# A change to a kernel

A Trainium2 kernel in raw Bass. Each change is traced through the code before it is run; then its result is given, and at the end why.

## The inputs

From the reference program:

~~~python
D_MODEL = 1024
BATCH = 1
SEQ = 512
DEPTH = 1
HEAD_DIM = D_MODEL // 16
RET_HEADS = 8
NSA_HEADS = 8
NSA_KV_GROUPS = 2
HEADS_PER_GROUP = NSA_HEADS // NSA_KV_GROUPS
RET_WIDTH = RET_HEADS * HEAD_DIM
NSA_WIDTH = NSA_HEADS * HEAD_DIM
MIX_WIDTH = RET_WIDTH + NSA_WIDTH
KV_WIDTH = NSA_KV_GROUPS * HEAD_DIM
RET_CHUNK = 128
RET_ROPE_BASE = 10000.0
NSA_ROPE_BASE = 500000.0
ROPE_DIM = HEAD_DIM // 4
CMP_BLOCK = 32
CMP_STRIDE = 16
CMP_HIDDEN = 256
SLC_BLOCK = 64
SLC_TOPK = 16
WINDOW = 512
NSA_QBLK = 64
NEG = -1e30
BIG = 1e9
EPS = 1e-6
SPLITS = (RET_WIDTH, RET_WIDTH, RET_WIDTH, RET_WIDTH, NSA_WIDTH, 6 * KV_WIDTH, 3 * NSA_HEADS, NSA_WIDTH)
PROJ_WIDTH = sum(SPLITS)
MLA_HEADS = 8
QK_NOPE = 64
QK_ROPE = 32
QK_HEAD = QK_NOPE + QK_ROPE
V_HEAD = 64
Q_LORA = 256
KV_LORA = 128
ROPE_THETA = 10000.0
Q_BLOCK = 128
RWKV_HEADS = 8
RWKV_HEAD = 64
RWKV_DIM = RWKV_HEADS * RWKV_HEAD
DECAY_LORA = 64
AAA_LORA = 64
GATE_LORA = 128
GN_EPS = 64e-5
PEER_HEADS = 8
TOPK = 16
def setup_inputs(seed=0):
    out = dict(first_inputs(seed))
    for name, value in second_inputs(seed + 1).items():
        if name != "x":
            out[name + "_2"] = value
    return out
def setup_inputs(seed=0):
    import zlib
    import numpy as np
    out = dict(_drawn_inputs(seed))
    spreads = {}
    factors = {'g_post': 3.475,
     'cmp_pe_k': 8.0,
     'cmp_w1_k': 3.345,
     'cmp_w2_k': 3.394,
     'cmp_pe_v': 8.0,
     'norm_mix_2': 5.172,
     'q_a_norm_2': 64.0,
     'w_uq_2': 19.383,
     'kv_a_norm_2': 64.0,
     'q_norm_2': 64.0,
     'k_norm_2': 64.0,
     'w_decay_up_2': 64.0,
     'w_aaa_up_2': 3.54,
     'aaa_base_2': 5.076,
     'k_k_2': 64.0,
     'k_a_2': 7.406,
     'r_k_2': 4.053,
     'ln_x_w_2': 64.0,
     'ln_x_b_2': 200.0,
     'norm_ffn_2': 37.6,
     'w_ukv_2': 4.844,
     'w_o_mla_2': 4.837,
     'decay_base_2': 8.0,
     'w_query_2': 8.0,
     'sub_keys1_2': 8.0,
     'sub_keys2_2': 8.0,
     'expert_down_2': 8.0,
     'expert_up_2': 8.0}
    for name, (base, spread) in spreads.items():
        noise = np.random.default_rng([zlib.crc32(name.encode()), seed]).standard_normal(out[name].shape)
        drawn = base * np.exp(spread * noise) if base else spread * noise
        out[name] = __import__('jax').numpy.asarray(drawn.astype(out[name].dtype))
    for name, factor in factors.items():
        out[name] = (out[name] * factor).astype(out[name].dtype)
    return out
~~~

## The kernel

This version passes the check below. Parts that the changes do not touch are left out, as marked.

~~~python
from contextlib import ExitStack
from dataclasses import dataclass
import numpy as np
import concourse.bass as bass
from concourse import mybir
F32 = mybir.dt.float32
F32R = mybir.dt.float32r
BF16 = mybir.dt.bfloat16
I32 = mybir.dt.int32
U32 = mybir.dt.uint32
ALU = mybir.AluOpType
ACT = mybir.ActivationFunctionType
AXX = mybir.AxisListType.X
ADD, SUB, MUL, MAX, MIN, EQ, POW = (ALU.add, ALU.subtract, ALU.mult, ALU.max, ALU.min, ALU.is_equal, ALU.pow)
P = 128
NT = 4
D = 1024
NJ = 8
H = 8
# ... lines 20 to 76 left out
    def then_inc(self, sem, n):
        return self
# ... lines 79 to 82 left out
        self.sem, self.step, self.n, self.total, self.values = sem, step, 0, 0, {}
        Sig.every.append(self)
    def up(self, *key):
        self.n += self.step
        self.values[key] = self.n
        return self.sem, self.step
    def __call__(self, *key):
        if Eng.counting and key not in self.values:
            return None
        return (self, self.values[key])
    def now(self):
        return (self, self.n)
# ... lines 95 to 100 left out
    def wait_ge(self, *values):
        for v in values:
            if v is None:
                continue
            s, n = v
            n = s.total if n is None else n
            if self.e is not None and self.seen.get(id(s), 0) < n:
                self.seen[id(s)] = n
                self.e.wait_ge(s.sem, n)
    def mark(self, name):
        self.marks[name] = [s.now() for s in self.sigs]
    def at(self, name):
        return self.marks.get(name, ()) if Eng.counting else self.marks[name]
# ... lines 114 to 124 left out
    def take(self, *key, at=None):
        if self.order is not None:
            prev = self.before.get(key)
        else:
            if at is None:
                at = self.turns[self.n] if self.turns else self.n % len(self.views)
                self.n += 1
            assert key not in self.used, key
            self.used.add(key)
            self.of[key] = at
            prev = self.held.get(at)
            self.held[at] = key
        if prev is None:
            return ()
        return self.back.get(prev, ()) if Eng.counting else self.back[prev]
    def __call__(self, *key):
        return self.views[self.of.get(key, 0) if Eng.counting else self.of[key]]
    def give(self, key, *values):
        self.back[key] = values
class Space:
    def __init__(self, ap, base, size):
        self.ap, self.at, self.end = ap, base, base + size
    def get(self, *shape):
        n = int(np.prod(shape))
        assert self.at + n <= self.end, (self.at, n, self.end)
        v = self.ap[:, self.at:self.at + n]
        self.at += n
        if len(shape) == 1:
            return v
        names = "abcd"[:len(shape)]
        return v.rearrange(f"p ({' '.join(names)}) -> p {' '.join(names)}",
                           **{names[k]: shape[k] for k in range(len(shape))})
    def rest(self):
        return Space(self.ap, self.at, self.end - self.at)
def bx(ap, axis, shape):
    return ap.unsqueeze(axis).to_broadcast(list(shape))
def tt(E, out_, a, b, op):
    return E.e.tensor_tensor(out_, a, b, op) if E.e else SKIP
def ts(E, out_, a, s1, s2, op0, op1=None):
    if not E.e:
        return SKIP
    return E.e.tensor_scalar(out_, a, s1, s2, op0, op1) if op1 is not None else E.e.tensor_scalar(out_, a, s1, None, op0)
def stt(E, out_, a, s, b, op0, op1):
    return E.e.scalar_tensor_tensor(out=out_, in0=a, scalar=s, in1=b, op0=op0, op1=op1) if E.e else SKIP
def red(E, out_, a, op, negate=None):
    return E.e.tensor_reduce(out_, a, AXX, op, negate=negate) if E.e else SKIP
def act(E, out_, a, f, **kw):
    return E.e.activation(out_, a, f, **kw) if E.e else SKIP
def cps(E, out_, a):
    return E.e.activation(out_, a, ACT.Copy) if E.e else SKIP
# ... lines 175 to 180 left out
def mm(E, out_, l, r, start, stop):
    return E.e.matmul(out_, l, r, start=start, stop=stop) if E.e else SKIP
# ... lines 183 to 190 left out
def step(stream, n=1):
    for _ in range(n):
        next(stream, None)
def drain(stream):
    for _ in stream:
        pass
def tr(E, out_, in_, ident):
    n = in_.shape[0]
    return E.e.transpose(out_, in_, ident[0:n, 0:n]) if E.e else SKIP
def halves(v, n, m, parts=P):
    return v[0:parts, 0:n * m].rearrange("p (a b) -> p a b", a=n)
def h3(ap):
    return ap.rearrange("p (h d) -> p h d", h=H)
def v4(ap):
    return ap.rearrange("p (a b) -> p a b", a=4)
def build(nc, A, out):
# ... lines 207 to 209 left out
    with ctx:
        T, V, S, G, Q = [Eng() for _ in range(5)]
        ALL = (T, V, S, G)
# ... lines 213 to 220 left out
        def meet(E, name):
            E.mark(name)
            meet_marked(E, name)
# ... lines 224 to 234 left out
        with nc.sbuf_tensor("low", [P, nlow], F32) as low, nc.sbuf_tensor("high", [P, nph], F32) as high:
# ... lines 236 to 241 left out
        C = {}
# ... lines 243 to 246 left out
        ident = C["ident"]
# ... lines 248 to 266 left out
        banks = [ctx.enter_context(nc.psum_tensor(f"ps{i}", [P, 512], F32))[:, :] for i in range(8)]
        ps, po = Slots(banks[0:6]), Slots(banks[6:8])
# ... lines 269 to 301 left out
        MOD = [("col", "w_ada", w, 0, half, 8 * w) for w in range(2) for half in range(2)]
# ... lines 303 to 308 left out
        def q_mod(m):
            _, src, w, _, half, _ = MOD[m]
# ... lines 311 to 521 left out
        rk = ph.get(NT, 512)
# ... lines 523 to 529 left out
        st = ph.get(64)
# ... lines 531 to 538 left out
        def tok(t):
            return slice(t * P, (t + 1) * P)
# ... lines 541 to 553 left out
            b = ps("turn", w, t)
# ... lines 555 to 559 left out
            cps(S, turned(w)[:, :, tok(t)], v4(ps("turn", w, t))).then_inc(*act1.up("turn", w, t))
            ps.give(("turn", w, t), act1.now())
        def v_rope(w, t):
            s, u = halves(ps(w, t), H, 64), h3(tmps(w, t))
            dst = h3(rots("rq", t) if w == "rq" else rk[:, t, :])
# ... lines 565 to 573 left out
        def g_rope(w, t):
            u = h3(tmps(w, t))
            dst = h3(rots("rq", t) if w == "rq" else rk[:, t, :])
# ... lines 577 to 604 left out
                rows, b = slice(64 * e, 64 * e + 64), ps("rs", t, e)
# ... lines 606 to 631 left out
                tt(V, v4(PTr[:, e, :]), v4(ps("rs", t, e)), dec, MUL).then_inc(*dve1.up("decayed", t, e))
# ... lines 633 to 699 left out
        def s_kv(t):
# ... lines 701 to 704 left out
            for kind in range(3):
                src = a[:, kind * 128:(kind + 1) * 128].rearrange("p (g d) -> p g d", g=2)
# ... lines 707 to 710 left out
            src = b[:, 0:128].rearrange("p (g d) -> p g d", g=2)
# ... lines 712 to 725 left out
        def g_kv(t):
            ca, sa = trig[:, 5 + t, 0, 16:24], trig[:, 5 + t, 1, 16:24]
            g_rope_part(pool1, tmps, ("ks", t), kvd[:, 2], 4, 8, ca, sa, act1("kv", t))
            g_rope_part(pool1, tmps, ("kw", t), kvd[:, 3], 4, 8, ca, sa, act1("kv", t))
        def pe_mix1():
            for w in ("rq", "rk"):
                for t in range(NT):
                    pe_proj(w, t)
                    yield
                    for x in ([t - 1] if t else []) + ([t] if t == NT - 1 else []):
                        src = rots("rq", x) if w == "rq" else rk[:, x, :]
# ... lines 737 to 880 left out
        def v_compress():
            V.wait_ge(d_cw.end())
            for x in range(2):
                for g in range(2):
                    for aa in range(2):
                        src = kc2[x][:, g, 1 + 16 * aa:1 + 16 * aa + 512].rearrange(
# ... lines 887 to 921 left out
        class Attn:
# ... lines 923 to 928 left out
                b = ps("S", self.sp, i)
# ... lines 930 to 951 left out
                red(V, it.nmx, ps("S", self.sp, i)[:, 0:n], MAX, negate=True).then_inc(*self.sv.up("max", i))
# ... lines 953 to 961 left out
                act(S, self.ring[i % 3][0][:, 0:n], ps("S", self.sp, i)[:, 0:n], ACT.Exp, bias=it.nmx, scale=it.scale,
                    accum_out=it.sum).then_inc(*self.sa.up("exp", i))
# ... lines 964 to 985 left out
            def turn(self, E, i):
# ... lines 987 to 1109 left out
        def nothing(*_):
# ... lines 1111 to 1235 left out
        mla_end = m2.at
# ... lines 1237 to 1254 left out
                    x = mm(T, ps("ps", i)[:, 0:n], hT[:, j, tok(t)], w[:, j, :], j == 0, j == NJ - 1)
# ... lines 1256 to 1264 left out
                cps(S, pst[:, i % 2, 0:n], ps("ps", i)[:, 0:n]).then_inc(*act4.up("ps", i))
# ... lines 1266 to 1286 left out
        def attend(E, done=nothing):
# ... lines 1288 to 1455 left out
        pe5, dve5, act5, pool5 = four("rwkv")
        peg, actg = steps(T, "pe_gate"), steps(S, "act_gate")
        d_c2, d_row, d_y = arrival("c2"), arrival("rows2"), arrival("y")
        d_mix = [arrival("mx0"), arrival("mx1")]
        d_gt = [arrival("gt0"), arrival("gt1")]
        top = Space(high[:, :], mla_end, nph - mla_end)
        r2 = Space(high[:, :], NT * 512, mla_end - NT * 512)
# ... lines 1463 to 1473 left out
        for nm, n in ROWS:
            row_of.append(rows2[:, o:o + n])
            o += n
        mu, dbase, abase, kkw, kaw, rkw, lnw, lnb = row_of
        pp = top.get(RW)
# ... lines 1479 to 1485 stand in the diff
        y_ = r2.get(512)
        X1 = r2.get(4, 2, P)
        BK = r2.get(4, 2, P)
        MM = r2.get(2, 4, 4, 64)
        Xb = [r2.get(4, 64) for _ in range(2)]
        XTb = [r2.get(4, 64) for _ in range(2)]
        T1b = [r2.get(4, 64) for _ in range(2)]
        AMb = [r2.get(4, 64) for _ in range(2)]
        BV, U, SA = [r2.get(512) for _ in range(3)]
        WT = r2.get(2, 4, 64)
# ... lines 1496 to 1502 stand in the diff
        def r_k_v(t):
            pr = prs[t % 2]
            return pr[:, 0:512], pr[:, 512:1024], pr[:, 1024:1536]
# ... lines 1506 to 1509 left out
            q_weights(("up",), (lambda s: s[0:64, 0:512], A["w_decay_up_2"]), (lambda s: s[64:128, 0:512], A["w_aaa_up_2"]),
                      (lambda s: s[:, 512:1024], A["w_gate_up_2"]), at=UP_SLOT)
        def sp_mix_load(t):
# ... lines 1513 to 1519 stand in the diff
            dma(Q, prs[t % 2], psd[t * P:(t + 1) * P, :]).then_inc(*d_mix[t % 2].up(t))
        def v_shift1(t):
            pr = prs[t % 2]
            V.wait_ge(d_mix[t % 2](t))
            tt(V, pr, pr, pp, SUB).then_inc(*dve5.up("sh1", t))
        def v_shift2(t):
            pr = prs[t % 2]
            V.wait_ge(dve5("sh1", t), d_row.end())
            tt(V, pr, pr, mu, MUL).then_inc(*dve5.up("sh2", t))
        def v_shift3(t):
            pr = prs[t % 2]
            V.wait_ge(dve5("sh2", t))
            tt(V, pr, pr, pp, ADD).then_inc(*dve5.up("p", t))
        def s_low(t):
            pr = prs[t % 2]
            S.wait_ge(dve5("p", t))
            act(S, pr[:, 1536:1600], pr[:, 1536:1600], ACT.Tanh).then_inc(*act5.up())
            act(S, pr[:, 1664:1792], pr[:, 1664:1792], ACT.Tanh, scale=0.5).then_inc(*act5.up("low", t))
        def v_low(t):
            gd = prs[t % 2][:, 1664:1792]
            V.wait_ge(act5("low", t))
            ts(V, gd, gd, 0.5, 0.5, MUL, ADD).then_inc(*dve5.up("low", t))
        def pe_lowT(t):
# ... lines 1543 to 1547 left out
        def v_lowT(t):
            V.wait_ge(pe5("lo", t))
            if t:
                V.wait_ge(pe5("up", t - 1))
            cp(V, loT, halves(ps("lo", t), 2, P)).then_inc(*dve5.up("loT", t))
            ps.give(("lo", t), dve5.now())
        def pe_up(t):
# ... lines 1555 to 1557 left out
            mm(T, ps("up", t, 0), loT[0:64, 0], wup[0:64, 0:512], True, True).then_inc(*pe5.up())
            mm(T, ps("up", t, 1), loT[64:128, 0], wup[64:128, 0:512], True, True).then_inc(*pe5.up())
            mm(T, ps("up", t, 2), loT[:, 1], wup[:, 512:1024], True, True).then_inc(*pe5.up("up", t))
        def v_up(t):
            V.wait_ge(pe5("up", t), d_row.end())
            tt(V, L, ps("up", t, 0), dbase, ADD).then_inc(*dve5.up())
            ps.give(("up", t, 0), dve5.now())
            tt(V, a_, ps("up", t, 1), abase, ADD).then_inc(*dve5.up("up", t))
            ps.give(("up", t, 1), dve5.now())
        def s_up(t):
            S.wait_ge(pe5("up", t))
            if t >= 2:
                S.wait_ge(dve5("end", t - 2))
            cps(S, gs[t % 2], ps("up", t, 2)).then_inc(*act5.up("g", t))
            ps.give(("up", t, 2), act5.now())
# ... lines 1573 to 1595 stand in the diff
            rs = rst[:, 32 * (t % 2):32 * (t % 2) + 32]
            V.wait_ge(dve5("y", t))
            red(V, rs[:, 16:24], h3(y_), ADD).then_inc(*dve5.up())
            V.wait_ge(dve5.now())
            ts(V, rs[:, 16:24], rs[:, 16:24], -1.0 / 64, None, MUL).then_inc(*dve5.up())
            V.wait_ge(dve5.now())
            tt(V, h3(y_), h3(y_), bx(rs[:, 16:24], 2, (P, H, 64)), ADD).then_inc(*dve5.up("centred", t))
        def g_mean(t):
            G.wait_ge(dve5("centred", t))
            tt(G, e3, y_, y_, MUL).then_inc(*pool5.up("ysq", t))
        def g_bonus(t):
            sb8 = rst[:, 32 * (t % 2) + 8:32 * (t % 2) + 16]
            G.wait_ge(dve5("bonus", t))
            if t:
                G.wait_ge(dve5("end", t - 1))
            tt(G, h3(bon), h3(r_k_v(t)[2]), bx(sb8, 2, (P, H, 64)), MUL).then_inc(*pool5.up("bonus", t))
        def v_var(t):
            rs = rst[:, 32 * (t % 2):32 * (t % 2) + 32]
            V.wait_ge(pool5("ysq", t))
            red(V, rs[:, 24:32], h3(e3), ADD).then_inc(*dve5.up())
            V.wait_ge(dve5.now())
            ts(V, rs[:, 24:32], rs[:, 24:32], 1.0 / 64, 64e-5, MUL, ADD).then_inc(*dve5.up("yms", t))
            V.wait_ge(pool5("yr", t))
            tt(V, h3(y_), h3(y_), bx(rs[:, 24:32], 2, (P, H, 64)), MUL).then_inc(*dve5.up())
            V.wait_ge(dve5.now())
            tt(V, y_, y_, lnw, MUL).then_inc(*dve5.up("lnw", t))
        def g_var(t):
            rs = rst[:, 32 * (t % 2):32 * (t % 2) + 32]
            G.wait_ge(dve5("yms", t))
            tt(G, rs[:, 24:32], rs[:, 24:32], nhalf[:, 0:8], POW).then_inc(*pool5.up("yr", t))
        def v_end(t):
            V.wait_ge(dve5("lnw", t))
            tt(V, y_, y_, lnb, ADD).then_inc(*dve5.up())
            V.wait_ge(dve5.now(), pool5("bonus", t))
            tt(V, y_, y_, bon, ADD).then_inc(*dve5.up())
            V.wait_ge(dve5.now(), act5("g", t))
            tt(V, y_, y_, gs[t % 2], MUL).then_inc(*dve5.up("end", t))
# ... lines 1633 to 1645 stand in the diff
            second(t - 1)
# ... lines 1647 to 1666 stand in the diff
            for n in range(4):
                w = jn(W.views[GATE_SLOT[n % 2]])
                for t in range(NT):
                    T.wait_ge(loaded("gate", n), *po.take("gate", n, t))
                    for j in range(NJ):
                        i = mm(T, po("gate", n, t), hT[:, j, tok(t)], w[:, j, :], j == 0, j == NJ - 1)
# ... lines 1673 to 1678 left out
        def act_gates():
            for n in range(4):
                for t in range(NT):
# ... lines 1682 to 1687 left out
                    act(S, wup[:, 1024 + 512 * k:1536 + 512 * k], po("gate", n, t), ACT.Tanh, scale=0.5).then_inc(*actg.up(n, t))
# ... lines 1689 to 1706 left out
        CH = (slice(0, 64), slice(64, 128))
        def col4(p):
            return slice(p * 64, p * 64 + 64)
        def v64(b):
            return b[:, 0:256].rearrange("p (a b) -> p a b", a=4)
        def state_ready(t, c):
# ... lines 1713 to 1718 stand in the diff
            for i, _ in enumerate(attend(T)):
                step(side, FIRST_AT.count(i))
                step(gates)
            for _ in mla.flush(T, nothing):
# ... lines 1723 to 1746 stand in the diff
                    for p in (2 * half_, 2 * half_ + 1):
                        for kind in range(2):
                            for c in range(2):
                                for e in range(2):
                                    o = (p % 2) * 256 + kind * 128
                                    i = mm(T, ps("mm", t, half_, e)[CH[c], o:o + 128].rearrange("p (a b) -> p a b", a=2),
                                           BK[CH[e], p, kind, CH[c]], X1[CH[e], p, :, CH[c]], True, True)
                    i.then_inc(*pe5.up("mm", t, half_))
                for e in range(2):
                    T.wait_ge(*ps.take("ab", t, e))
                for p in range(4):
                    for c in range(2):
# ... lines 1759 to 1765 stand in the diff
                        T.wait_ge(pool5("am", t, l, e), dve5("X", t, l - 1, e), *ps.take("t1", t, l, e))
                        for p in range(4):
                            for ch in CH:
                                i = mm(T, ps("t1", t, l, e)[ch, col4(p)], AMb[e][ch, p], Xb[e][ch, p], True, True)
                        i.then_inc(*pe5.up("t1", t, l, e))
                    for e in range(2):
                        if l < 5:
                            T.wait_ge(*ps.take("xa", t, l, e))
                        T.wait_ge(act5("t1", t, l, e), pool5("XT0", t, e), *ps.take("xb", t, l, e))
                        if l < 5:
                            for p in range(4):
                                for ch in CH:
                                    mm(T, ps("xa", t, l, e)[ch, col4(p)], XTb[e][ch, p], T1b[e][ch, p], True, True)
                        for p in range(4):
                            for ch in CH:
# ... lines 1781 to 1833 stand in the diff
            W.give(("up",), peg.now(), d_gt[0].end(), d_gt[1].end())
            meet_marked(T, "rwkv")
        def dve_rwkv():
            side = first_tile(V)
            for i, _ in enumerate(attend(V, v_omla)):
                step(side, FIRST_AT.count(i))
            for _ in mla.flush(V, v_omla):
# ... lines 1841 to 1877 stand in the diff
                    for e in range(2):
                        tt(V, MM[:, e, 2 * half_:2 * half_ + 2].rearrange("p a b c -> p a (b c)"),
                           halves(ps("mm", t, half_, e), 2, 256), mk, MUL).then_inc(*dve5.up("mm", t, half_, e))
                        ps.give(("mm", t, half_, e), dve5.now())
                V.wait_ge(pe5("ab", t))
                for e in range(2):
                    tt(V, Xb[e], v64(ps("ab", t, e)), bx(K2["m1"], 1, (P, 4, 64)), MUL).then_inc(*dve5.up("X0", t, e))
                    ps.give(("ab", t, e), dve5.now())
# ... lines 1886 to 1891 stand in the diff
                        if l < 5:
                            tt(V, Xb[e], Xb[e], v64(ps("xa", t, l, e)), ADD).then_inc(*dve5.up())
                            ps.give(("xa", t, l, e), dve5.now())
                        V.wait_ge(pool5("XT0", t, e))
# ... lines 1896 to 1920 stand in the diff
            v_mean(NT - 1)
            v_var(NT - 1)
            v_end(NT - 1)
            meet(V, "rwkv")
            v_split_low(0)
            low_block(V, 0)
        def act_rwkv():
            gates = act_gates()
            side = first_tile(S)
            for i, _ in enumerate(attend(S)):
                step(side, FIRST_AT.count(i))
                step(gates)
            for _ in mla.flush(S, nothing):
# ... lines 1934 to 1957 stand in the diff
                        S.wait_ge(pe5("t1", t, l, e))
                        cps(S, T1b[e], v64(ps("t1", t, l, e))).then_inc(*act5.up("t1", t, l, e))
                        ps.give(("t1", t, l, e), act5.now())
                    step(between)
                S.wait_ge(pe5("bv", t))
                cps(S, BV, ps("bv", t)).then_inc(*act5.up("bv", t))
# ... lines 1964 to 1986 stand in the diff
            step(gates, 8)
            meet_marked(S, "rwkv")
            s_block(0)
            drain(gates)
        def pool_rwkv():
            side = first_tile(G)
            for i, _ in enumerate(attend(G)):
                step(side, FIRST_AT.count(i))
            for _ in mla.flush(G, nothing):
                step(side)
            drain(side)
# ... lines 1998 to 2012 stand in the diff
                    tt(G, XTb[e], XTb[e], bx(K2["id2"], 1, (P, 4, 64)), ADD).then_inc(*pool5.up("XT0", t, e))
                for l in range(1, 6):
                    for e in range(2):
                        if l < 5:
# ... lines 2017 to 2025 stand in the diff
        def sp_rwkv():
            gates = sp_gates()
            q_gate(0)
            for E in ALL:
                Q.wait_ge(*E.at("mla"))
            side = first_tile(Q)
            for i, _ in enumerate(attend(Q)):
# ... lines 2033 to 2036 left out
                step(gates)
            for _ in mla.flush(Q, nothing):
                step(side)
# ... lines 2040 to 2056 stand in the diff
        STREAM = [rows8(A[nm]) for nm in ("w_o_mla_2", "w_o_rwkv_2")]
        STREAM += [rows8(A["w_out_2"][:, n * 512:n * 512 + 512]) for n in range(2)]
        STREAM += [rows8(A["w_query_2"][:, n * 512:n * 512 + 512]) for n in range(4)]
# ... lines 2060 to 2074 left out
        def q_block(i):
            src = STREAM[i]
# ... lines 2077 to 2128 left out
        def pe_split_into(w):
            src = omla if w == 0 else orr
# ... lines 2131 to 2735 left out
        for _ in range(2):
# ... lines 2737 to 2811 left out
~~~

## The check

Each version is built for the chip and then run in the instruction-level simulator with its race detector on. The run must end, and the outputs must be finite and agree with the reference within bounds. A version can fail by a data race, a semaphore race, a deadlock, NaN or inf, wrong values, a read of memory that it has not written, or a refusal by the build. The simulator fills memory that was never written with NaN and refuses most reads of bytes that still belong to an earlier tile. The race detector takes semaphore waits and drains, with what follows from them, as order. Queue order serves between TensorE's matmuls and transposes, except in the row-tile case below; on another engine it does not order a compute instruction's write after an earlier compute instruction's read, whatever the distance. It also counts as data races, when nothing orders them, two engines on one PSUM bank and 32-partition quadrant, reads included; two matmuls from different row tiles of one tiling mode into one bank and quadrant; and two Pool instructions in which different Q7 cores both read or both write the same 16 partitions, the cores being counted from each operand's start partition. A wait on an engine's compute instruction covers its earlier compute instructions. Most reads of SBUF or PSUM bytes last written under another tensor's name are refused, padding included.

## Change 1, to the kernel above

~~~diff
--- before.py
+++ after.py
@@ -1479,7 +1479,8 @@
         prs = [top.get(RW) for _ in range(2)]
         loT = top.get(2, P)
         rst = top.get(64)
-        L, a_, e1, e2, bt_, kh = [top.get(512) for _ in range(6)]
+        L, a_, e1, e2 = [top.get(512) for _ in range(4)]
+        bts, khs = [[top.get(512)] for _ in range(2)]
         e3 = trig.rearrange("p a b c -> p (a b c)")[:, 0:512]
         gs = [top.get(512) for _ in range(2)]
         kks = [top.get(512) for _ in range(2)]
@@ -1496,7 +1497,9 @@
         T_ = [r2.get(4, P) for _ in range(3)]
         PCm = r2.get(2, 4, P)
         pcc = r2.get(4, 2)
-        bon = Space(high[:, :], mla_end - 512, 512).get(512)
+        bts.append(r2.get(512))
+        bon, khx = [Space(high[:, :], mla_end - 1024 + 512 * i, 512).get(512) for i in range(2)]
+        khs.append(khx)
         UP_SLOT, GATE_SLOT = 0, (2, 1)
         wup = W.views[UP_SLOT]
         oro = A["orw"]
@@ -1513,7 +1516,7 @@
             if t:
                 Q.wait_ge(dve5("p", t - 1))
             if t >= 2:
-                Q.wait_ge(*[x for E in ALL for x in E.at(("tile", t - 1))])
+                Q.wait_ge(pe5("yy", t - 2), dve5("y", t - 2), pool5("bonus", t - 2))
             else:
                 Q.wait_ge(d_ps[0].end(), d_ps[1].end(), d_psz.end())
             dma(Q, pp, psd[1 + t * P:1 + (t + 1) * P, :]).then_inc(*d_mix[t % 2].up(t))
@@ -1573,23 +1576,23 @@
             S.wait_ge(dve5("up", t))
             act(S, L, L, ACT.Tanh, scale=0.5).then_inc(*act5.up())
             act(S, a_, a_, ACT.Tanh, scale=0.5).then_inc(*act5.up("up", t))
-        def v_key(t):
+        def v_key0(t):
             kk, k_ = kks[t % 2], r_k_v(t)[1]
-            rs = rst[:, 32 * (t % 2):32 * (t % 2) + 8]
             V.wait_ge(act5("up", t))
             ts(V, L, L, -0.5 * EM05, -0.5 * EM05, MUL, ADD).then_inc(*dve5.up("L", t))
-            ts(V, a_, a_, 0.5, 0.5, MUL, ADD).then_inc(*dve5.up())
+            ts(V, a_, a_, 0.5, 0.5, MUL, ADD).then_inc(*dve5.up("a", t))
             tt(V, kk, k_, kkw, MUL).then_inc(*dve5.up("kk0", t))
+        def g_key0(t):
+            G.wait_ge(dve5("kk0", t))
+            tt(G, e3, kks[t % 2], kks[t % 2], MUL).then_inc(*pool5.up("kksq", t))
+        def v_key1(t):
+            rs = rst[:, 32 * (t % 2):32 * (t % 2) + 8]
             V.wait_ge(pool5("kksq", t))
             red(V, rs, h3(e3), ADD).then_inc(*dve5.up("kksum", t))
             V.wait_ge(dve5("kksum", t))
             ts(V, rs, rs, 1e-24, None, MAX).then_inc(*dve5.up("kkms", t))
-            V.wait_ge(pool5("kkr", t))
-            tt(V, h3(kk), h3(kk), bx(rs, 2, (P, H, 64)), MUL).then_inc(*dve5.up("kk", t))
-        def g_key(t):
+        def g_key1(t):
             rs = rst[:, 32 * (t % 2):32 * (t % 2) + 8]
-            G.wait_ge(dve5("kk0", t))
-            tt(G, e3, kks[t % 2], kks[t % 2], MUL).then_inc(*pool5.up("kksq", t))
             G.wait_ge(dve5("kkms", t))
             tt(G, rs, rs, nhalf[:, 0:8], POW).then_inc(*pool5.up("kkr", t))
         def v_mean(t):
@@ -1633,13 +1636,19 @@
         def sp_end(t):
             Q.wait_ge(dve5("end", t))
             dma(Q, oro[t * P:(t + 1) * P, :], y_).then_inc(*d_y.up(t))
+        def head_of(E):
+            def v_turn(t):
+                v_low(t)
+                v_lowT(t)
+            return {V: (nothing, v_shift1, v_shift2, v_shift3, v_turn, v_up, v_key0, v_key1),
+                    Q: (sp_mix_load,) + (nothing,) * 7,
+                    S: (nothing, nothing, nothing, s_low, nothing, s_up, nothing, nothing),
+                    G: (nothing,) * 6 + (g_key0, g_key1),
+                    T: (nothing,) * 4 + (pe_lowT, pe_up, nothing, nothing)}[E]
         def beside(E, t):
             tail = {V: (v_mean, v_var, v_end), G: (g_mean, g_var, nothing), Q: (nothing, nothing, sp_end)}.get(E, (nothing,) * 3)
-            head = {V: (nothing, v_shift1, v_shift2, v_shift3, v_low, v_lowT, v_up, v_key),
-                    Q: (sp_mix_load,) + (nothing,) * 7, S: (nothing,) * 4 + (s_low, nothing, s_up, nothing),
-                    G: (nothing,) * 7 + (g_key,), T: (nothing,) * 5 + (pe_lowT, pe_up, nothing)}[E]
             first, second, third = tail if t else (nothing,) * 3
-            load, sh1, sh2, sh3, low, turned_, up, key = head if t + 1 < NT else (nothing,) * 8
+            load, sh1, sh2, sh3, turn, up, key0, key1 = head_of(E) if t + 1 < NT else (nothing,) * 8
             load(t + 1)
             first(t - 1)
             yield
@@ -1647,20 +1656,15 @@
             yield
             third(t - 1)
             yield
-            for piece in (sh1, sh2, sh3, low):
+            sh1(t + 1)
+            sh2(t + 1)
+            yield
+            for piece in (sh3, turn, up, key0, key1):
                 piece(t + 1)
                 yield
-            turned_(t + 1)
-            up(t + 1)
-            yield
-            key(t + 1)
-            yield
         FIRST_AT = (0, 12, 14, 16, 18, 20, 22, 24)
         def first_tile(E):
-            head = {V: (nothing, v_shift1, v_shift2, v_shift3, v_low, v_lowT, v_up, v_key),
-                    Q: (sp_mix_load,) + (nothing,) * 7, S: (nothing,) * 4 + (s_low, nothing, s_up, nothing),
-                    G: (nothing,) * 7 + (g_key,), T: (nothing,) * 5 + (pe_lowT, pe_up, nothing)}[E]
-            for f in head:
+            for f in head_of(E):
                 f(0)
                 yield
         def pe_gates():
@@ -1713,6 +1717,66 @@
             return dve5("Ts", t - 1 + c, 1 - c) if t or c else pool5("T0")
         def hs(h):
             return slice(h * 64, h * 64 + 64)
+        def pe_state(t):
+            n_T = 2 * t
+            for c in range(2):
+                rw = slice(64 * c, 64 * c + 64)
+                Tc = T_[(n_T + c) % 3]
+                bt_, kh, v_ = bts[t % 2], khs[t % 2], r_k_v(t)[2]
+                T.wait_ge(act5("wt", t), state_ready(t, c), *ps.take("sa", t, c))
+                for p in range(4):
+                    i = mm(T, ps("sa", t, c)[rw, tok(p)], WT[:, c, p], Tc[:, p], True, True)
+                i.then_inc(*pe5.up("sa", t, c))
+                yield
+                T.wait_ge(dve5("sa", t, c), *ps.take("y", t, c))
+                for p in range(4):
+                    i = mm(T, ps("y", t, c)[rw, tok(p)], X1[:, p, 1, rw], Tc[:, p], True, True)
+                i.then_inc(*pe5.up("y", t, c))
+                if (t, c) != (NT - 1, 1):
+                    T.wait_ge(*ps.take("st", t, c))
+                    b = ps("st", t, c)
+                    for p in range(4):
+                        mm(T, b[:, tok(p)], kh[rw, tok(p)], v_[rw, tok(p)], True, False)
+                        i = mm(T, b[:, tok(p)], bt_[rw, tok(p)], SA[rw, tok(p)], False, True)
+                    i.then_inc(*pe5.up("st", t, c))
+                yield
+            T.wait_ge(*ps.take("yy", t))
+            for h in range(H):
+                for ch in CH:
+                    mm(T, ps("yy", t)[ch, hs(h)], MM[ch, h % 2, h // 2, 1, :], SA[ch, hs(h)], True, False)
+                    i = mm(T, ps("yy", t)[ch, hs(h)], MM[ch, h % 2, h // 2, 3, :], v_[ch, hs(h)], False, True)
+            i.then_inc(*pe5.up("yy", t))
+            yield
+        def dve_state(t):
+            n_T = 2 * t
+            for c in range(2):
+                rw = slice(64 * c, 64 * c + 64)
+                Tc, Tn = T_[(n_T + c) % 3], T_[(n_T + c + 1) % 3]
+                V.wait_ge(pe5("sa", t, c), act5("u", t), pe5("yy", t - 1) if t else pool5("T0"))
+                tt(V, SA[rw, :], ps("sa", t, c)[rw, :], U[rw, :], ADD).then_inc(*dve5.up("sa", t, c))
+                ps.give(("sa", t, c), dve5.now())
+                yield
+                if (t, c) != (NT - 1, 1):
+                    V.wait_ge(pe5("st", t, c))
+                    tt(V, Tn, Tc, v4(ps("st", t, c)), ADD).then_inc(*dve5.up("Tn", t, c))
+                    ps.give(("st", t, c), dve5.now())
+                    V.wait_ge(dve5("Tn", t, c), pool5("pc", t))
+                    tt(V, Tn, Tn, PCm[:, c], MUL).then_inc(*dve5.up("Ts", t, c))
+                yield
+            V.wait_ge(pe5("yy", t), act5("y", t, 1))
+            tt(V, y_, y_, ps("yy", t), ADD).then_inc(*dve5.up("y", t))
+            ps.give(("yy", t), dve5.now())
+            yield
+        def act_state(t):
+            for c in range(2):
+                rw = slice(64 * c, 64 * c + 64)
+                yield
+                S.wait_ge(pe5("y", t, c))
+                if t:
+                    S.wait_ge(d_y(t - 1))
+                cps(S, y_[rw, :], ps("y", t, c)[rw, :]).then_inc(*act5.up("y", t, c))
+                ps.give(("y", t, c), act5.now())
+                yield
         def pe_rwkv():
             gates = pe_gates()
             side = first_tile(T)
@@ -1723,24 +1787,32 @@
                 step(side)
             drain(side)
             meet(T, "mla2")
-            n_T = 0
-            for t in range(NT):
-                meet(T, ("tile", t))
-                kk, v_ = kks[t % 2], r_k_v(t)[2]
+            state = iter(())
+            for t in range(NT):
+                bt_, kh, kk, v_ = bts[t % 2], khs[t % 2], kks[t % 2], r_k_v(t)[2]
                 between = beside(T, t)
+                step(state)
                 T.wait_ge(dve5("L", t), d_c2.end(), *ps.take("cum", t))
                 mm(T, ps("cum", t), K2["tri"], L, True, True).then_inc(*pe5.up("cum", t))
                 T.wait_ge(*ps.take("pc", t))
                 for p in range(4):
                     i = mm(T, ps("pc", t)[:, 2 * p:2 * p + 2], L[:, tok(p)], K2["sel"], True, True)
                 i.then_inc(*pe5.up("pc", t))
-                step(gates, 8)
-                for n, src in enumerate((kk, prs[t % 2][:, 0:512], bt_, kh)):
-                    T.wait_ge(dve5("all", t), *ps.take("x", t, n))
+                step(gates, 3)
+                step(state, 2)
+                for n, src in ((1, prs[t % 2][:, 0:512]), (3, kh), (2, bt_)):
+                    T.wait_ge(dve5("scaled", t, n), *ps.take("x", t, n))
                     for p in range(4):
                         i = tr(T, ps("x", t, n)[:, tok(p)], src[:, tok(p)], ident)
                     i.then_inc(*pe5.up("x", t, n))
-                T.wait_ge(act5("x", t, 2), dve5("x", t, 3))
+                step(state)
+                T.wait_ge(dve5("scaled", t, 0), *ps.take("x", t, 0))
+                for p in range(4):
+                    i = tr(T, ps("x", t, 0)[:, tok(p)], kk[:, tok(p)], ident)
+                i.then_inc(*pe5.up("x", t, 0))
+                step(state)
+                step(gates)
+                T.wait_ge(act5("x", t, 0), act5("x", t, 2), dve5("x", t, 1), dve5("x", t, 3))
                 for half_ in range(2):
                     for e in range(2):
                         T.wait_ge(*ps.take("mm", t, half_, e))
@@ -1759,7 +1831,7 @@
                         for e in range(2):
                             i = mm(T, ps("ab", t, e)[CH[c], col4(p)], X1[CH[e], p, 0, CH[c]], BK[CH[e], p, 0, CH[c]], True, True)
                 i.then_inc(*pe5.up("ab", t))
-                step(gates, 2)
+                step(gates, 4)
                 for l in range(1, 6):
                     step(gates)
                     for e in range(2):
@@ -1781,53 +1853,38 @@
                                 i = mm(T, ps("xb", t, l, e)[ch, col4(p)], T1b[e][ch, p], XTb[e][ch, p], True, True)
                         i.then_inc(*pe5.up("xb", t, l, e))
                     step(between)
-                T.wait_ge(dve5("X", t, 5, 1), *ps.take("bv", t))
+                T.wait_ge(dve5("mm", t, 1, 1), *ps.take("bv", t))
                 for h in range(H):
                     for ch in CH:
                         i = mm(T, ps("bv", t)[ch, hs(h)], MM[ch, h % 2, h // 2, 2, :], v_[ch, hs(h)], True, True)
                 i.then_inc(*pe5.up("bv", t))
                 step(between)
                 step(gates)
-                T.wait_ge(act5("bv", t), *ps.take("u", t))
+                T.wait_ge(dve5("X", t, 5, 1), act5("bv", t), *ps.take("u", t))
                 for h in range(H):
                     for ch in CH:
                         i = mm(T, ps("u", t)[ch, hs(h)], XTb[h % 2][ch, h // 2], BV[ch, hs(h)], True, True)
                 i.then_inc(*pe5.up("u", t))
-                step(between)
                 for c in range(2):
                     T.wait_ge(*ps.take("wt", t, c))
                 for h in range(H):
                     for c in range(2):
                         i = mm(T, ps("wt", t, c)[CH[h % 2], col4(h // 2)], kk[CH[c], hs(h)], XTb[h % 2][CH[c], h // 2], True, True)
                 i.then_inc(*pe5.up("wt", t))
+                step(gates)
                 step(between)
-                for c in range(2):
-                    rw = slice(64 * c, 64 * c + 64)
-                    Tc = T_[n_T % 3]
-                    step(gates)
-                    T.wait_ge(act5("wt", t), state_ready(t, c), *ps.take("sa", t, c))
-                    for p in range(4):
-                        i = mm(T, ps("sa", t, c)[rw, tok(p)], WT[:, c, p], Tc[:, p], True, True)
-                    i.then_inc(*pe5.up("sa", t, c))
-                    if c == 0:
-                        T.wait_ge(*po.take("y", t))
-                    T.wait_ge(dve5("sa", t, c), *ps.take("st", t, c))
-                    for p in range(4):
-                        i = mm(T, po("y", t)[rw, tok(p)], X1[:, p, 1, rw], Tc[:, p], True, True)
-                    i.then_inc(*pe5.up("y", t, c))
-                    b = ps("st", t, c)
-                    for p in range(4):
-                        mm(T, b[:, tok(p)], kh[rw, tok(p)], v_[rw, tok(p)], True, False)
-                        i = mm(T, b[:, tok(p)], bt_[rw, tok(p)], SA[rw, tok(p)], False, True)
-                    i.then_inc(*pe5.up("st", t, c))
-                    n_T += 1
-                    step(between)
-                T.wait_ge(*ps.take("yy", t))
-                for h in range(H):
-                    for ch in CH:
-                        mm(T, ps("yy", t)[ch, hs(h)], MM[ch, h % 2, h // 2, 1, :], SA[ch, hs(h)], True, False)
-                        i = mm(T, ps("yy", t)[ch, hs(h)], MM[ch, h % 2, h // 2, 3, :], v_[ch, hs(h)], False, True)
-                i.then_inc(*pe5.up("yy", t))
+                step(gates)
+                step(between)
+                step(gates, 2)
+                step(between)
+                state = pe_state(t)
+            step(state)
+            step(gates, 3)
+            step(state)
+            step(gates, 3)
+            step(state)
+            step(gates, 2)
+            drain(state)
             T.mark("rwkv")
             pe_split_into(0)
             drain(gates)
@@ -1841,37 +1898,41 @@
                 step(side)
             drain(side)
             meet(V, "mla2")
-            n_T = 0
-            for t in range(NT):
-                meet(V, ("tile", t))
-                kk = kks[t % 2]
+            state = iter(())
+            for t in range(NT):
+                kk, bt_, kh = kks[t % 2], bts[t % 2], khs[t % 2]
                 r_, k_, v_ = r_k_v(t)
                 sb8 = rst[:, 32 * (t % 2) + 8:32 * (t % 2) + 16]
+                rs = rst[:, 32 * (t % 2):32 * (t % 2) + 8]
                 between = beside(V, t)
-                V.wait_ge(dve5("kk", t))
-                stt(V, bt_, kk, -1.0, a_, MUL, MUL).then_inc(*dve5.up())
+                V.wait_ge(dve5("a", t))
                 stt(V, kh, a_, -1.0, kaw, ADD, MUL).then_inc(*dve5.up())
                 V.wait_ge(dve5.now())
                 stt(V, kh, kh, 1.0, k_, ADD, MUL).then_inc(*dve5.up())
                 V.wait_ge(dve5.now())
-                tt(V, e2, r_, kh, MUL).then_inc(*dve5.up())
-                V.wait_ge(dve5.now())
-                tt(V, e2, e2, rkw, MUL).then_inc(*dve5.up())
-                V.wait_ge(dve5.now())
-                red(V, sb8, h3(e2), ADD).then_inc(*dve5.up("bonus", t))
-                V.wait_ge(act5("e1", t))
-                tt(V, r_, r_, e1, MUL).then_inc(*dve5.up("r", t))
-                V.wait_ge(act5("e1n", t), pe5("pc", t))
+                tt(V, e3, r_, kh, MUL).then_inc(*dve5.up("rk", t))
+                step(state)
+                V.wait_ge(pool5("kkr", t))
+                tt(V, h3(kk), h3(kk), bx(rs, 2, (P, H, 64)), MUL).then_inc(*dve5.up("kk", t))
+                V.wait_ge(dve5("kk", t))
+                stt(V, bt_, kk, -1.0, a_, MUL, MUL).then_inc(*dve5.up("bt", t))
+                V.wait_ge(pe5("pc", t), act5("e1n", t))
                 tt(V, L, ps("cum", t), L, SUB).then_inc(*dve5.up("Lx", t))
                 ps.give(("cum", t), dve5.now())
-                V.wait_ge(act5("e2", t))
-                tt(V, kk, kk, e2, MUL).then_inc(*dve5.up())
-                tt(V, kh, kh, e1, MUL).then_inc(*dve5.up())
-                tt(V, bt_, bt_, e1, MUL).then_inc(*dve5.up("all", t))
+                step(state)
+                V.wait_ge(dve5("rk", t))
+                tt(V, r_, r_, e1, MUL).then_inc(*dve5.up("scaled", t, 1))
+                tt(V, kh, kh, e2, MUL).then_inc(*dve5.up("scaled", t, 3))
+                V.wait_ge(dve5("bt", t))
+                tt(V, bt_, bt_, e2, MUL).then_inc(*dve5.up("scaled", t, 2))
+                step(state)
+                V.wait_ge(act5("eL", t))
+                tt(V, kk, kk, L, MUL).then_inc(*dve5.up("scaled", t, 0))
                 for n, dst in ((1, X1[:, :, 1]), (3, BK[:, :, 1])):
-                    V.wait_ge(pe5("x", t, n))
+                    V.wait_ge(pe5("x", t, n), pe5("y", t - 1, 1) if t else None)
                     cp(V, dst, v4(ps("x", t, n))).then_inc(*dve5.up("x", t, n))
                     ps.give(("x", t, n), dve5.now())
+                step(state, 2)
                 mk = bx(K2["mm"], 1, (P, 2, 256))
                 for half_ in range(2):
                     V.wait_ge(pe5("mm", t, half_))
@@ -1886,6 +1947,8 @@
                 for e in range(2):
                     V.wait_ge(dve5("X0", t, e))
                     tt(V, Xb[e], Xb[e], bx(K2["id2"], 1, (P, 4, 64)), ADD).then_inc(*dve5.up("X", t, 0, e))
+                V.wait_ge(pool5("e3", t))
+                red(V, sb8, h3(e3), ADD).then_inc(*dve5.up("bonus", t))
                 for l in range(1, 6):
                     for e in range(2):
                         V.wait_ge(pe5("xb", t, l, e))
@@ -1896,25 +1959,9 @@
                         tt(V, XTb[e], XTb[e], v64(ps("xb", t, l, e)), ADD).then_inc(*dve5.up("X", t, l, e))
                         ps.give(("xb", t, l, e), dve5.now())
                     step(between)
-                step(between, 3)
-                for c in range(2):
-                    rw = slice(64 * c, 64 * c + 64)
-                    Tc, Tn = T_[n_T % 3], T_[(n_T + 1) % 3]
-                    if n_T == 0:
-                        V.wait_ge(pool5("T0"))
-                    V.wait_ge(pe5("sa", t, c), act5("u", t))
-                    tt(V, SA[rw, :], ps("sa", t, c)[rw, :], U[rw, :], ADD).then_inc(*dve5.up("sa", t, c))
-                    ps.give(("sa", t, c), dve5.now())
-                    V.wait_ge(pe5("st", t, c))
-                    tt(V, Tn, Tc, v4(ps("st", t, c)), ADD).then_inc(*dve5.up("Tn", t, c))
-                    ps.give(("st", t, c), dve5.now())
-                    V.wait_ge(dve5("Tn", t, c), pool5("pc", t))
-                    tt(V, Tn, Tn, PCm[:, c], MUL).then_inc(*dve5.up("Ts", t, c))
-                    n_T += 1
-                    step(between)
-                V.wait_ge(pe5("yy", t), act5("y", t))
-                tt(V, y_, y_, ps("yy", t), ADD).then_inc(*dve5.up("y", t))
-                ps.give(("yy", t), dve5.now())
+                step(between, 4)
+                state = dve_state(t)
+            drain(state)
             V.mark("matrices")
             V.wait_ge(dve5.now())
             v_split_copy(0)
@@ -1934,24 +1981,29 @@
                 step(side)
             drain(side)
             meet(S, "mla2")
-            for t in range(NT):
-                meet(S, ("tile", t))
+            state = iter(())
+            for t in range(NT):
                 between = beside(S, t)
-                S.wait_ge(pe5("cum", t), dve5("bonus", t))
+                step(state)
+                S.wait_ge(pe5("cum", t), dve5("scaled", t - 1, 2) if t else None)
                 act(S, e1, ps("cum", t), ACT.Exp).then_inc(*act5.up("e1", t))
-                S.wait_ge(dve5("r", t))
-                act(S, e1, ps("cum", t), ACT.Exp, scale=-1.0).then_inc(*act5.up("e1n", t))
-                S.wait_ge(dve5("Lx", t))
-                act(S, e2, L, ACT.Exp).then_inc(*act5.up("e2", t))
-                S.wait_ge(pe5("pc", t))
+                act(S, e2, ps("cum", t), ACT.Exp, scale=-1.0).then_inc(*act5.up("e1n", t))
+                S.wait_ge(pe5("pc", t), pool5("pc", t - 1) if t else None)
                 act(S, pcc, halves(ps("pc", t), 4, 2), ACT.Exp).then_inc(*act5.up("pcc", t))
                 ps.give(("pc", t), act5.now())
-                step(gates, 8)
-                for n, dst in ((0, X1[:, :, 0]), (2, BK[:, :, 0])):
-                    S.wait_ge(pe5("x", t, n))
-                    cps(S, dst, v4(ps("x", t, n))).then_inc(*act5.up("x", t, n))
-                    ps.give(("x", t, n), act5.now())
-                step(gates, 2)
+                S.wait_ge(dve5("Lx", t))
+                act(S, L, L, ACT.Exp).then_inc(*act5.up("eL", t))
+                step(gates, 3)
+                step(state, 2)
+                S.wait_ge(pe5("x", t, 2), pe5("ab", t - 1) if t else None)
+                cps(S, BK[:, :, 0], v4(ps("x", t, 2))).then_inc(*act5.up("x", t, 2))
+                ps.give(("x", t, 2), act5.now())
+                step(state)
+                S.wait_ge(pe5("x", t, 0))
+                cps(S, X1[:, :, 0], v4(ps("x", t, 0))).then_inc(*act5.up("x", t, 0))
+                ps.give(("x", t, 0), act5.now())
+                step(state)
+                step(gates, 5)
                 for l in range(1, 6):
                     step(gates)
                     for e in range(2):
@@ -1964,23 +2016,23 @@
                 ps.give(("bv", t), act5.now())
                 step(between)
                 step(gates)
-                S.wait_ge(pe5("u", t))
+                S.wait_ge(pe5("u", t), dve5("sa", t - 1, 1) if t else None)
                 cps(S, U, ps("u", t)).then_inc(*act5.up("u", t))
                 ps.give(("u", t), act5.now())
-                step(between)
                 S.wait_ge(pe5("wt", t))
                 for c in range(2):
                     cps(S, WT[:, c], v64(ps("wt", t, c))).then_inc(*act5.up("wt", t))
                     ps.give(("wt", t, c), act5.now())
+                step(gates)
                 step(between)
-                for c in range(2):
-                    step(gates)
-                    step(between)
-                S.wait_ge(pe5("y", t, 1))
-                if t:
-                    S.wait_ge(d_y(t - 1))
-                cps(S, y_, po("y", t)).then_inc(*act5.up("y", t))
-                po.give(("y", t), act5.now())
+                step(gates)
+                step(between)
+                step(gates, 2)
+                step(between)
+                state = act_state(t)
+            step(state, 3)
+            step(gates, 8)
+            drain(state)
             S.mark("rwkv")
             S.wait_ge(*V.at("matrices"))
             s_split_into(0)
@@ -1998,15 +2050,15 @@
             meet(G, "mla2")
             fill(G, T_[0], 0.0).then_inc(*pool5.up("T0"))
             for t in range(NT):
-                meet(G, ("tile", t))
                 between = beside(G, t)
-                for c in range(2):
-                    G.wait_ge(act5("pcc", t))
-                    tt(G, PCm[:, c], bx(C["bd"], 1, (P, 4, P)), bx(pcc[:, :, c], 2, (P, 4, P)), MUL).then_inc(*pool5.up("pc", t))
+                G.wait_ge(dve5("rk", t))
+                tt(G, e3, e3, rkw, MUL).then_inc(*pool5.up("e3", t))
                 for e in range(2):
-                    G.wait_ge(dve5("mm", t, 1, e))
+                    G.wait_ge(dve5("mm", t, 1, e), pe5("xb", t - 1, 5, e) if t else None)
                     tt(G, AMb[e], MM[:, e, :, 0, :], bx(K2["mt"][:, 64:128], 1, (P, 4, 64)), MUL).then_inc(*pool5.up("am", t, 1, e))
                 for e in range(2):
+                    if t:
+                        G.wait_ge(pe5("wt", t - 1))
                     tt(G, XTb[e], MM[:, e, :, 0, :], bx(K2["mt"][:, 0:64], 1, (P, 4, 64)), MUL).then_inc(*pool5.up("XTm", t, e))
                 for e in range(2):
                     G.wait_ge(pool5("XTm", t, e))
@@ -2017,9 +2069,14 @@
                             G.wait_ge(pe5("t1", t, l, e))
                             tt(G, AMb[e], MM[:, e, :, 0, :], bx(K2["mt"][:, (l + 1) * 64:(l + 2) * 64], 1, (P, 4, 64)),
                                MUL).then_inc(*pool5.up("am", t, l + 1, e))
+                    if l == 5:
+                        for c in range(2):
+                            G.wait_ge(act5("pcc", t), dve5("Ts", t - 1, 1) if t else None)
+                            tt(G, PCm[:, c], bx(C["bd"], 1, (P, 4, P)), bx(pcc[:, :, c], 2, (P, 4, P)), MUL).then_inc(
+                                *pool5.up("pc", t))
+                        g_bonus(t)
                     step(between)
-                g_bonus(t)
-                step(between, 5)
+                step(between, 4)
             g_mean(NT - 1)
             g_var(NT - 1)
             meet(G, "rwkv")
@@ -2040,17 +2097,14 @@
             drain(side)
             for t in range(NT):
                 between = beside(Q, t)
-                step(between)
-                step(gates, 10)
+                step(gates, 8)
                 for l in range(5):
                     step(gates)
                     step(between)
-                step(gates)
-                step(between, 3)
-                step(gates, 2)
-                step(between)
+                step(gates, 5)
+                step(between, 4)
             q_block(0)
-            step(gates, 8)
+            step(gates, 16)
             return gates
         actw, dvew, poolw = steps(S, "act_split"), steps(V, "dve_split"), steps(G, "pool_split")
         HI = Slots(whi)
~~~

### Trace

1. The hunks, in order.
 - Buffers: `bts` and `khs` get two 512-column buffers each; `bon` moves to `mla_end - 1024` and `khs[1]` takes the last 512.
 - `sp_mix_load`: the waits for slot `prs[t % 2]` become `yy`, `y` and `bonus` of t-2.
 - `v_key`/`g_key` split into key0/key1; `head_of` feeds `beside` and `first_tile`.
 - New `pe_state`, `dve_state` and `act_state` run tile t-1's state inside tile t. `y` moves from `po` to two takes of `ps`.
 - PE, V, S and G loops: `meet(E, ("tile", t))` goes and point waits arrive; in the Q loop only the steps change. `e3` (trig) now also holds r·kh.

2. Do the generators come out even? `beside` has nine segments: load, second, third, shifts, sh3, turn, up, key0, key1. V makes 5+4 steps, PE 5+1+3, S 5+1+3, G 5+4, Q 5+4, all nine. `pe_state` and `dve_state` have five segments; PE steps 1+2+1+1 and V 1+1+1+2. `act_state` has four, and S makes five steps. Nothing is left unrun before `state` is replaced.

3. Does the interleave deadlock at tile 1 (state of tile 0)?
 - PE: sa0, cum, pc, y0/st0, sa1, x1/x3/x2, y1/st1, x0, yy, mm.
 - V: kh, rk, SA0, kk, bt, Lx, Ts0, scaled 1/3/2, SA1, scaled 0, copies x1/x3, Ts1, y, mm.
 - S: e1, e1n, pcc, eL, y0, x2, y1, x0.
 - PE's y0 needs SA0, which needs only sa0. V's Lx needs pc, already issued. sa1 needs Ts0, which needs st0. x1 needs scaled, which stands before V's wait on sa1. V's x1 copy needs y1, and y1 needs SA1, earlier on V. No edge points forward.

4. Do the six `ps` banks add a cycle? The takes of a middle tile are sa0, cum, pc, y0, st0, sa1, x1, x3, x2, y1, st1, x0, yy, four mm, two ab, 28 level banks, bv, lo, u, two wt and three up: 55. Each take waits for the holder six earlier. sa0 follows u, x1 follows sa0 (V's SA0), x3 follows cum, x2 follows pc, y1 follows y0 (S), x0 follows sa1, yy follows x1 (V's copy, before V's wait on yy), and mm follows x3, x2, y1 and st1. ab1 follows yy, given by `ps.give(("yy", t), dve5.now())` before V's mm. Tile 0 (cum, pc, four x, mm) and the last state (after xb, bv, u and wt) release likewise.

5. Can the gate streams block? PE takes 3+1+4+5+1+1+1+2 = 18 steps per tile; S takes 3+5+5+1+1+1+2 = 18; Q takes 8+5+5 = 18. At the end S waits for y(3,0) before its eight steps, while PE runs three gate steps first. There are 16 gate units, and at least 25 attend steps (FIRST_AT reaches 24) plus 72 come before. So either the streams are exhausted or a unit spans more than six steps, and three steps then take at most one new bank; `po` has two. The yields themselves are left out.

6. `e3` has three uses. V writes r·kh after `V.wait_ge(dve5.now())`, which covers its own earlier reduction of kk². G multiplies after `dve5("rk", t)`, and V reduces after `pool5("e3", t)`. `g_mean(t-1)` rewrites it only after `centred`, later on V than the `bonus` reduction; `g_key0(t+1)` waits for `kk0`, later than the variance reduction. The order is closed at each hand-over.

7. With the tile meets gone, which reuse lost its guard?
 - `X1[:, :, 1]`: V waits `pe5("y", t-1, 1)`. `X1[:, :, 0]`: S waits x0, behind ab(t-1) on PE. `BK[:, :, 0]` has `pe5("ab", t-1)`.
 - MM: yy(t-1) still reads it; V's write waits `pe5("mm", t, half_)`, issued after yy.
 - AMb waits `xb(t-1,5,e)`; XTb waits `pe5("wt", t-1)`, which follows u.
 - U waits `dve5("sa", t-1, 1)`. WT waits this tile's wt, after sa(t-1,1) on PE.
 - SA waits yy of the tile before, past its st matmuls.
 - PCm waits `Ts(t-1,1)`; pcc waits `pool5("pc", t-1)`.
 - e1 and e2 wait `scaled(t-1, 2)`, the last reader on V.
 - L and `a_` are rewritten in `v_up(t+1)` after `pe5("up", t+1)`; PE's x0 and x2 before it waited for V's scaled products.
 - `y_`: `S.wait_ge(d_y(t - 1))`.

8. Double buffers. st(t-1) reads `khs[(t-1)%2]` while V writes `khs[t%2]`; the latter's last reader, st(t-2,1), precedes mm(t-1), which V waited for. `load(t+1)` overwrites v_ of t-1: `Q.wait_ge(pe5("yy", t - 2), dve5("y", t - 2), pool5("bonus", t - 2))`, in the loader's numbering, names all late readers. `kks[(t+1)%2]` is rewritten behind wt(t-1) through up(t+1).

9. T_ rotates by 2t+c modulo 3: (0,0) reads 0 and writes 1, (0,1) reads 1 and writes 2, (1,0) reads 2 and writes 0. Slot 0's reader y(0,0) precedes st(1,0) on PE. V's read of Tc follows Ts through `state_ready`, sa and st. (3,1) skips st, and its Ts is never awaited.

10. PSUM. In a middle tile y1 takes y0's bank after S has given it back (step 4), and each is written and read only in `[rw]`. cum is read by S and then by V after `e1n`, so the two do not collide. The Trainium skill's PSUM page says a first matmul clears bits across the bank in the quadrants written; each `st` and `yy` group closes before the next start, so no open sum is lost.

11. Arithmetic: e1 = exp(cum) multiplies r, e2 = exp(-cum) multiplies kh and bt, and L = exp(cum − L) multiplies kk. The old code used the same factors. bt is formed from the normalised kk before that kk is scaled: `V.wait_ge(dve5("bt", t))` stands before the overwrite. On V itself queue order does not give the check this order; it takes waits and drains, with what follows from them.

12. Is `pool5("yr")` or `bonus` circular? `g_bonus(t)` at l = 5 needs end(t-1), V's third segment, after l = 3. `v_var` needs `ysq` and `yr`, G's segments one and two, gated on t1(1) and t1(2), already run. No cycle appears.

13. In `first_tile`, `pe_lowT` now shares index 4 with `v_low`. V's index 4 waits for S's index 3 and PE's index 4, and PE waits only for V's first half. This closes if attend's dependences stay within an iteration; its body is left out.

14. Space: r2 now takes 11784 columns from 2048, to 13832. The top 1024 are taken without an assert against r2, so `mla_end` must be at least 14856; its value is not printed and the total cannot be closed. The `top` sum is unchanged (six 512s).

15. No fault is established by the printed lines. The riskiest access is V's overwrite of `X1[:, :, 1]` while the previous tile's y still reads it, closed by `pe5("y", t - 1, 1) if t else None`. The remaining doubts are the unprinted `mla_end` and the attend order. The forecast is a pass.

Verdict before the run: it passes the check (chance of passing: 79 in 100).

### Result

The version passed the check. It also gave the right result on a Trainium2 chip.

## Why change 1 passed

A near version failed with a data race:

~~~text
PsumBankConflict: PSUM bank conflict (core 0): DVE READ(ps4) and the earlier Activation READ(ps4) both use PSUM bank 4, partitions 0-31, and nothing orders them: the earlier instruction is Activation instruction #331 and engine DVE is only synchronized with Activation instructions through #329.
Prior Instruction I-2354 : ACT Activation out=[dt.float32@high_set+29318:[[33392, 128], [1, 512]]] in=[dt.float32@ps4_set:[[512, 128], [1, 512]], 0, -1, 0] func=ActivationFunctionType.Exp  update:S[act_rwkv]++1
[cut]
~~~

From that version to this one:

~~~diff
--- before.py
+++ after.py
@@ -1917,8 +1917,7 @@
                 V.wait_ge(dve5("kk", t))
                 stt(V, bt_, kk, -1.0, a_, MUL, MUL).then_inc(*dve5.up("bt", t))
-                V.wait_ge(pe5("pc", t))
+                V.wait_ge(pe5("pc", t), act5("e1n", t))
                 tt(V, L, ps("cum", t), L, SUB).then_inc(*dve5.up("Lx", t))
-                V.wait_ge(act5("e1n", t))
-                ps.give(("cum", t), act5.now(), dve5.now())
+                ps.give(("cum", t), dve5.now())
                 step(state)
                 V.wait_ge(dve5("rk", t))
~~~

The place where the near version broke is the PSUM bank of `cum`. Scalar reads it twice, for `e1` and `e2` (`act(S, e1, ps("cum", t), ACT.Exp)`, then the same with `scale=-1.0`), and Vector reads it once in `tt(V, L, ps("cum", t), L, SUB)`. Reads by two engines on one bank and 32-partition quadrant count as a conflict; the check states this, and the Trainium skill's PSUM page reports that ScalarE-read with VectorE-read raises it.

Here Vector first executes `V.wait_ge(pe5("pc", t), act5("e1n", t))`, which covers both activations. The kernel before the change held the same two waits in front of that subtraction.

The near version waited only for `pe5("pc", t)` and put `V.wait_ge(act5("e1n", t))` after the subtraction. That order does not protect the read. Its message fits: Vector's read of `ps4` is unordered with Activation #331, an `Exp` from `ps4`, while Vector is synchronized only through #329. The pair is the `L` subtraction and one of the two `cum` activations, the only printed `Exp` instructions on `act_rwkv` that read 512 columns of PSUM. In the passing version `ps.give(("cum", t), dve5.now())` suffices, since Vector's read itself follows both activations.

The trace in hindsight. The forecast was right. Step 10 decided it: "cum is read by S and then by V after `e1n`, so the two do not collide". Step 15 chose another riskiest access, the overwrite of `X1[:, :, 1]`; its closing wait is real, but the near run broke at `cum`.

The recount agrees: nine `beside` segments, 18 gate steps per tile on each of PE, S and Q, 55 bank takes, and 11784, 13832 and 14856 columns. 

Step 5 rested on unprinted gate yields, step 13 on the unprinted `attend`, and step 14 on an unprinted `mla_end`. The pass settles that none of these breaks this version under the check; the chip also gave the right result.

To carry over. When waits are thinned so that two engines read one PSUM bank, check that a wait stands before the second engine's read, not merely before the bank is given back: on this bank and quadrant two reads conflict too.
